# Pool (gpsimd) instruction order in the last head's steps: splitting the output projection weights against normalising attention outputs

A Trainium2 kernel in raw Bass, reviewed for correctness before it was run.

## The reference

~~~python
import math
import jax, jax.numpy as jnp
from jax import lax
import numpy as np
D_MODEL = 1024
BATCH = 1
SEQ = 2048
DEPTH = 1
CHUNK = 64
Q_BLOCK = 128
N_MIXERS = 3
D_FF = 4 * D_MODEL
EPS = 1e-6
A_HEADS = 8
A_HEAD_DIM = D_MODEL // (2 * A_HEADS)
A_V_DIM = 2 * A_HEAD_DIM
POOL_WINDOWS = (2, 4, 8, 16)
POOL_GROUP = D_MODEL // len(POOL_WINDOWS)
C_HEADS = 8
C_HEAD_DIM = D_MODEL // C_HEADS
C_KV_HEADS = 2
IDX_HEADS = 8
IDX_DIM = 64
TOPK_MAX = 256
C_SPLIT_SIZES = (C_HEADS * C_HEAD_DIM, C_KV_HEADS * C_HEAD_DIM, C_KV_HEADS * C_HEAD_DIM,
                 IDX_HEADS * IDX_DIM, IDX_DIM, IDX_HEADS)
C_IN = sum(C_SPLIT_SIZES)
kernel_name = "hybrid_diffattn_pool_dsa_trunk"
def _n_layers_of(mixer):
    return len([i for i in range(DEPTH) if i % N_MIXERS == mixer])
def rms_norm(x, g):
    xf = x.astype(jnp.float32)
    y = xf * lax.rsqrt(jnp.mean(xf * xf, axis=-1, keepdims=True) + EPS)
    return (y * g.astype(jnp.float32)).astype(x.dtype)
def diff_attention(h, w_in, q_g, k_g, lq1, lk1, lq2, lk2, sub_g, w_out, lambda_init):
    B, S, _ = h.shape
    H, Dh = A_HEADS, A_HEAD_DIM
    q, k, v = jnp.split(h @ w_in, 3, axis=-1)
    q = rms_norm(q.reshape(B, S, H, 2, Dh), q_g)
    k = rms_norm(k.reshape(B, S, H, 2, Dh), k_g)
    v = v.reshape(B, S, H, A_V_DIM)
    f32 = jnp.float32
    lam = (jnp.exp(jnp.sum(lq1.astype(f32) * lk1.astype(f32)))
           - jnp.exp(jnp.sum(lq2.astype(f32) * lk2.astype(f32))) + lambda_init)
    nb = S // Q_BLOCK
    qb = q.reshape(B, nb, Q_BLOCK, H, 2, Dh).transpose(1, 0, 2, 3, 4, 5)
    key_chunk = jnp.arange(S) // CHUNK
    scale = Dh ** -0.5
    def block(args):
        qi, bi = args
        q_chunk = (bi * Q_BLOCK + jnp.arange(Q_BLOCK)) // CHUNK
        mask = key_chunk[None, :] <= q_chunk[:, None]
        s = jnp.einsum('bqhmd,bshmd->bhmqs', qi, k).astype(f32) * scale
        s = jnp.where(mask, s, -jnp.inf)
        p = jax.nn.softmax(s, axis=-1)
        pd = (p[:, :, 0] - lam * p[:, :, 1]).astype(v.dtype)
        return jnp.einsum('bhqs,bshe->bqhe', pd, v)
    o = lax.map(block, (qb, jnp.arange(nb)))
    o = o.transpose(1, 0, 2, 3, 4).reshape(B, S, H, A_V_DIM)
    o = rms_norm(o, sub_g) * (1.0 - lambda_init)
    return o.reshape(B, S, H * A_V_DIM) @ w_out
def pool_mixer(h, w_group, scale):
    B, S, D = h.shape
    hf = h.astype(jnp.float32)
    cs = jnp.pad(jnp.cumsum(hf, axis=1), ((0, 0), (1, 0), (0, 0)))
    t = jnp.arange(S)
    outs = []
    for g, w in enumerate(POOL_WINDOWS):
        c = cs[:, :, g * POOL_GROUP:(g + 1) * POOL_GROUP]
        prev = jnp.pad(c, ((0, 0), (w - 1, 0), (0, 0)))[:, :S]
        count = jnp.minimum(t + 1, w).astype(jnp.float32)
        mean = (c[:, 1:] - prev) / count[None, :, None]
        outs.append(mean - hf[:, :, g * POOL_GROUP:(g + 1) * POOL_GROUP])
    pooled = jnp.stack(outs, axis=2).astype(h.dtype)
    y = jnp.einsum('bsgc,gce->bsge', pooled, w_group).reshape(B, S, D)
    return y * scale
def dsa_attention(h, w_in, q_g, k_g, w_out):
    B, S, _ = h.shape
    H, G, Dh = C_HEADS, C_KV_HEADS, C_HEAD_DIM
    R = H // G
    f32 = jnp.float32
    offsets = list(np.cumsum(C_SPLIT_SIZES)[:-1])
    q, k, v, iq, ik, iw = jnp.split(h @ w_in, offsets, axis=-1)
    q = rms_norm(q.reshape(B, S, G, R, Dh), q_g)
    k = rms_norm(k.reshape(B, S, G, Dh), k_g)
    v = v.reshape(B, S, G, Dh)
    iq = iq.reshape(B, S, IDX_HEADS, IDX_DIM)
    iw = iw * (IDX_HEADS ** -0.5)
    topk = min(TOPK_MAX, S // 4)
    nb = S // Q_BLOCK
    qb = q.reshape(B, nb, Q_BLOCK, G, R, Dh).transpose(1, 0, 2, 3, 4, 5)
    iqb = iq.reshape(B, nb, Q_BLOCK, IDX_HEADS, IDX_DIM).transpose(1, 0, 2, 3, 4)
    iwb = iw.reshape(B, nb, Q_BLOCK, IDX_HEADS).transpose(1, 0, 2, 3)
    key_chunk = jnp.arange(S) // CHUNK
    def block(args):
        qi, iqi, iwi, bi = args
        q_chunk = (bi * Q_BLOCK + jnp.arange(Q_BLOCK)) // CHUNK
        admissible = key_chunk[None, :] <= q_chunk[:, None]
        logits = jnp.einsum('bqhd,bsd->bqhs', iqi, ik).astype(f32) * (IDX_DIM ** -0.5)
        score = jnp.einsum('bqh,bqhs->bqs', iwi.astype(f32), jax.nn.relu(logits))
        score = jnp.where(admissible[None], score, -jnp.inf)
        _, idx = lax.top_k(score, topk)
        valid = (idx // CHUNK) <= q_chunk[None, :, None]
        k_sel = jax.vmap(lambda kk, ii: kk[ii])(k, idx)
        v_sel = jax.vmap(lambda vv, ii: vv[ii])(v, idx)
        s = jnp.einsum('bqgrd,bqjgd->bqgrj', qi, k_sel).astype(f32) * (Dh ** -0.5)
        s = jnp.where(valid[:, :, None, None, :], s, -jnp.inf)
        p = jax.nn.softmax(s, axis=-1).astype(v.dtype)
        return jnp.einsum('bqgrj,bqjgd->bqgrd', p, v_sel)
    o = lax.map(block, (qb, iqb, iwb, jnp.arange(nb)))
    o = o.transpose(1, 0, 2, 3, 4, 5).reshape(B, S, H * Dh)
    return o @ w_out
def setup_inputs(seed: int = 0) -> dict:
    key = jax.random.key(seed)
    ks = jax.random.split(key, 24)
    f32 = jnp.float32
    nA, nB, nC = _n_layers_of(0), _n_layers_of(1), _n_layers_of(2)
    def w(k, shape, fan_in, gain=1.0):
        return jax.random.normal(k, shape, f32) * (gain * fan_in ** -0.5)
    def g(k, shape):
        return 1.0 + 0.02 * jax.random.normal(k, shape, f32)
    def lam(k, shape):
        return 0.1 * jax.random.normal(k, shape, f32)
    return {
        "x": jax.random.normal(ks[0], (BATCH, SEQ, D_MODEL), f32),
        "norm1_g": g(ks[1], (DEPTH, D_MODEL)),
        "norm2_g": g(ks[2], (DEPTH, D_MODEL)),
        "a_w_in": w(ks[3], (nA, D_MODEL, 3 * D_MODEL), D_MODEL),
        "a_q_norm_g": g(ks[4], (nA, A_HEAD_DIM)),
        "a_k_norm_g": g(ks[5], (nA, A_HEAD_DIM)),
        "a_lambda_q1": lam(ks[6], (nA, A_HEAD_DIM)),
        "a_lambda_k1": lam(ks[7], (nA, A_HEAD_DIM)),
        "a_lambda_q2": lam(ks[8], (nA, A_HEAD_DIM)),
        "a_lambda_k2": lam(ks[9], (nA, A_HEAD_DIM)),
        "a_subln_g": g(ks[10], (nA, A_V_DIM)),
        "a_w_out": w(ks[11], (nA, A_HEADS * A_V_DIM, D_MODEL), A_HEADS * A_V_DIM, 0.5),
        "b_w_group": w(ks[12], (nB, len(POOL_WINDOWS), POOL_GROUP, POOL_GROUP), POOL_GROUP),
        "b_scale": g(ks[13], (nB, D_MODEL)),
        "c_w_in": w(ks[14], (nC, D_MODEL, C_IN), D_MODEL),
        "c_q_norm_g": g(ks[15], (nC, C_HEAD_DIM)),
        "c_k_norm_g": g(ks[16], (nC, C_HEAD_DIM)),
        "c_w_out": w(ks[17], (nC, C_HEADS * C_HEAD_DIM, D_MODEL), C_HEADS * C_HEAD_DIM, 0.5),
        "mlp_w1": w(ks[18], (DEPTH, D_MODEL, D_FF), D_MODEL),
        "mlp_w2": w(ks[19], (DEPTH, D_FF, D_MODEL), D_FF, 0.5),
    }
def reference(x, norm1_g, norm2_g, a_w_in, a_q_norm_g, a_k_norm_g, a_lambda_q1, a_lambda_k1,
              a_lambda_q2, a_lambda_k2, a_subln_g, a_w_out, b_w_group, b_scale, c_w_in,
              c_q_norm_g, c_k_norm_g, c_w_out, mlp_w1, mlp_w2):
    h = x
    for i in range(DEPTH):
        m, j = i % N_MIXERS, i // N_MIXERS
        u = rms_norm(h, norm1_g[i])
        if m == 0:
            lambda_init = 0.8 - 0.6 * math.exp(-0.3 * i)
            y = diff_attention(u, a_w_in[j], a_q_norm_g[j], a_k_norm_g[j], a_lambda_q1[j],
                               a_lambda_k1[j], a_lambda_q2[j], a_lambda_k2[j], a_subln_g[j],
                               a_w_out[j], lambda_init)
        elif m == 1:
            y = pool_mixer(u, b_w_group[j], b_scale[j])
        else:
            y = dsa_attention(u, c_w_in[j], c_q_norm_g[j], c_k_norm_g[j], c_w_out[j])
        h = h + y
        u = rms_norm(h, norm2_g[i])
        h = h + jnp.square(jax.nn.relu(u @ mlp_w1[i])) @ mlp_w2[i]
    return h
_drawn_inputs = setup_inputs
def setup_inputs(seed=0):
    import zlib
    import numpy as np
    out = dict(_drawn_inputs(seed))
    spreads = {}
    factors = {'norm1_g': 3.651,
     'norm2_g': 4.854,
     'a_q_norm_g': 7.743,
     'a_k_norm_g': 6.673,
     'a_lambda_q1': 5.427,
     'a_lambda_k2': 8.0,
     'a_subln_g': 6.43}
    for name, (base, spread) in spreads.items():
        noise = np.random.default_rng([zlib.crc32(name.encode()), seed]).standard_normal(out[name].shape)
        drawn = base * np.exp(spread * noise) if base else spread * noise
        out[name] = __import__('jax').numpy.asarray(drawn.astype(out[name].dtype))
    for name, factor in factors.items():
        out[name] = (out[name] * factor).astype(out[name].dtype)
    return out
~~~

## The kernel before

This version deadlocked:

~~~text
DeadlockException: Deadlock detected!
simulate(): machine quiescent with 52 timeline(s) still parked — deadlock:
  core 0 I-13160: parked on SemWait { wait: SyncWait { sync_type: semaphore, id: 192, ant_name: Some("multiplied"), wait_mode: sem_ge_imm, wait_value: Some(1), wait_reg: None }, receive_overhead_ns: 11 }
  core 0 I-24637: parked on DeviceAcquire { device: Engine { engine: PE, component: WAIT_STAGE }, role: OTHER, parts: DeviceParts { mask: 65535, mode: 0 } }
  core 0 I-24637: parked on SemWait { wait: SyncWait { sync_type: semaphore, id: 183, ant_name: Some("w_out_lo_set"), wait_mode: sem_ge_imm, wait_value: Some(7), wait_reg: None }, receive_overhead_ns: 29 }
  core 0 I-24638: parked on DeviceAcquire { device: Engine { engine: PE, component: WAIT_STAGE }, role: OTHER, parts: DeviceParts { mask: 65535, mode: 0 } }
  core 0 I-24639: parked on DeviceAcquire { device: Engine { engine: PE, component: WAIT_STAGE }, role: OTHER, parts: DeviceParts { mask: 65535, mode: 0 } }
  core 0 I-24641: parked on DeviceAcquire { device: Engine { engine: PE, component: WAIT_STAGE }, role: OTHER, parts: DeviceParts { mask: 65535, mode: 0 } }
  core 0 I-24642: parked on DeviceAcquire { device: Engine { engine: PE, component: WAIT_STAGE }, role: OTHER, parts: DeviceParts { mask: 65535, mode: 0 } }
  core 0 I-24643: parked on DeviceAcquire { device: Engine { engine: PE, component: WAIT_STAGE }, role: OTHER, parts: DeviceParts { mask: 65535, mode: 0 } }
[cut]
~~~

Parts that the change does not touch are left out, as marked.

~~~python
from contextlib import ExitStack
from dataclasses import dataclass
import concourse.bass as bass
from concourse import mybir
F32 = mybir.dt.float32
F32R = mybir.dt.float32r
BF16 = mybir.dt.bfloat16
ACT = mybir.ActivationFunctionType
ALU = mybir.AluOpType
AX = mybir.AxisListType
P = 128
S, D, DFF = 2048, 1024, 4096
H, DH = 8, 64
HD = 2 * DH
NT = S // P
KT = D // P
HALF = KT // 2
BANK = 512
TPB = BANK // P
EPS = 1e-6
SCALE = DH ** -0.5
LAMBDA_INIT = 0.2
MASKED = -1e30
US = 4
BIG = 8
OUT0 = 4
LEAD = 12
SPLIT_AT = NT - LEAD - 1
TURNED_WITH = ((1,), (2,), (3,), (4, 5), (6,), (7,), (8, 9), (10,), (11,), (12,), (13,), (14,), (15,))
# ... lines 30 to 52 left out
GROUPS = sum(banks_of(t) for t in range(NT))
PIECES = sum(count_of(t) for t in range(NT))
WIDE = sum(count_of(t) for t in range(NT) if count_of(t) > 1)
# ... lines 56 to 82 left out
LAST_USERS = last_users()
# ... lines 84 to 105 left out
TURNS = {what: i for i, what in enumerate(turn_order())}
TURN_LIST = list(TURNS)
CT = 8
CHUNKS = NT // CT
FT = 4
MADE = ("a11", "a12", "s3", "a22", "s2", "s4", "s1")
FACTORS = ("a11", "a12", "s2", "s1", "s3", "s4", "a22")
NP = len(FACTORS)
# ... lines 114 to 136 left out
STAGE, STAGED = stage_places()
Y_STAGE = {11: (4, 0), 12: (6, 0), 13: (4, 1), 14: (6, 1), 15: (2, 1)}
Y_STAGED = {(0, 0): (), (0, 1): (15,), (1, 1): (13, 14), (1, 0): (11, 12)}
def staged_through(t, place):
    return sum(STAGE[i // 2, o][0] == place for i in range(t + 1) for o in made_with(i))
def attention_engines(nc, ctx, x, norm1_g, w_in, q_g, k_g, lambdas, w_out, sub_g, norm2_g, o_dram, u_dram,
                      h_dram, u_ops, at, banks, mlp):
    def sb(name, shape, dt=F32):
        return ctx.enter_context(nc.sbuf_tensor(name, shape, dt))
    def sem(name):
        return ctx.enter_context(nc.semaphore(name))
    u_ring = at("u_ring", [P, US, 2, KT, P], F32R, 0)
    q_hi = at("q_hi", [P, 2, S], F32R, 64)
    q_lo = at("q_lo", [P, 2, S], F32R, 80)
# ... lines 151 to 156 left out
    w_raw = at("w_raw", [P, 4, 2, 3, HD], F32, 160)
    w_hi = at("w_hi", [P, KT, 3 * HD], F32R, 172)
    w_lo = at("w_lo", [P, KT, 3 * HD], F32R, 184)
    w_out_hi = at("w_out_hi", [P, KT, D], F32R, 0)
    w_out_lo = at("w_out_lo", [P, KT, D], F32R, 32)
    w_out_raw = at("w_out_raw", [P, KT, D], F32, 32)
    g2_row = at("g2_row", [P, D], F32, 160)
    o_in = at("o_in", [P, D], F32, 164)
# ... lines 165 to 238 left out
    u_hi_set, u_lo_set = sem("u_hi_set"), sem("u_lo_set")
    u_stored = [sem(f"u_stored{n}") for n in range(US)]
    u_loaded = [sem(f"u_loaded{n}") for n in range(US)]
    w_loaded = [sem(f"w_loaded{n}") for n in range(4)]
    w_hi_set, w_lo_set = sem("w_hi_set"), [sem(f"w_lo_set{n}") for n in range(4)]
# ... lines 244 to 274 left out
    ALL = H * NT
# ... lines 276 to 297 left out
    def pe_project(pe, n, half, quarters=(0, 1)):
        hp, j = split(n)
        if quarters[0] == 0:
# ... lines 301 to 307 left out
            else:
                pe.wait_ge(u_loaded[n % US], 16 * ((n - NT) // US + 1))
        u = u_ring[:, n % US]
        for q in quarters:
            for kt in range(half * HALF + q * 2, half * HALF + q * 2 + 2):
                for part, w in ((0, w_hi), (0, w_lo), (1, w_hi)):
                    last = pe.matmul(proj[:, 0:3 * HD], u[:, part, kt, :], w[:, kt, :],
                                     start=(kt == 0 and part == 0 and w is w_hi),
                                     stop=(kt == KT - 1 and part == 1))
        if quarters[-1] == 1:
            last.then_inc(proj_half, 1)
# ... lines 319 to 567 left out
    def load_u(sp, n):
        sp.wait_ge(proj_half, 2 * (n - US) + 2)
        if n - NT < US:
            sp.wait_ge(u_stored[n % US], 16 * (NT // US))
        sp.dma_start(u_ring[:, n % US].rearrange("p a k r -> p (a k r)").bitcast(F32), u_dram[n % NT])\
          .then_inc(u_loaded[n % US], 16)
    def high_w_out(act, kt):
        act.wait_ge(proj_half, 2 * (ALL - US + kt // 2 + 1))
        act.wait_ge(w_out_loaded[kt // HALF], 16 * HALF)
        act.activation(w_out_hi[:, kt, :], w_out_raw[:, kt, :], ACT.Copy).then_inc(w_out_hi_set, 1)
    def low_w_out(engine, kt):
        engine.wait_ge(w_out_hi_set, kt + 1)
        engine.tensor_tensor(w_out_lo[:, kt, :], w_out_raw[:, kt, :], w_out_hi[:, kt, :].bitcast(F32),
# ... lines 581 to 613 left out
    def pe_turn_o(pe, t):
# ... lines 615 to 618 left out
        for n in range(2):
            wait_slot(pe, "o", t, n)
            for c in range(HALF):
                kt = n * HALF + c
                rows = o_row(t)[:, kt * P:(kt + 1) * P]
                if t >= NT - 2 and kt == KT - 1:
                    pe.wait_ge(o_normed, ALL - NT + t + 1)
                    rows = o_sum[:, t % 2, :]
# ... lines 627 to 644 left out
    def pe_product(pe, t, d, parts=(0, 1)):
# ... lines 646 to 657 left out
        for part in parts:
            for kt in range(part * HALF, part * HALF + HALF):
                if t == 0 and d == 0:
                    pe.wait_ge(w_out_lo_set, kt + 1)
                for o, w in ((ot_hi, w_out_hi), (ot_hi, w_out_lo), (ot_lo, w_out_hi)):
                    last = pe.matmul(product_bank(t, d)[:, 0:BANK], o[:, t % 2, kt * P:(kt + 1) * P], w[:, kt, cols],
                                     start=(kt == 0 and o is ot_hi and w is w_out_hi),
                                     stop=(kt == KT - 1 and o is ot_lo))
        if parts[-1] == 1:
            last.then_inc(multiplied, 1)
# ... lines 668 to 712 left out
        pair = t // 2
        place, uses = STAGE[pair, o]
        sums = {"s3": 1, "s2": 2, "s1": 3, "s4": 4}
        name = MADE[o]
        row = {"a11": u2_bank(t, 0), "a12": u2_bank(t, 1), "a22": u2_bank(t, 1), "s3": sum_row,
               "s1": sum_row, "s2": full[:, 0, :], "s4": full[:, 1, :]}[name]
        if name in sums:
            act.wait_ge(u2_sum_set, 4 * pair + sums[name])
        else:
            act.wait_ge(u2_turned, 2 * t + (1 if name == "a11" else 2))
            if name == "a22":
                act.wait_ge(u2_sum_set, 4 * pair + sums["s2"])
        if uses:
            act.wait_ge(u2_stored[place], 16 * uses)
        elif place < 8:
            act.wait_ge(scored, scores_through(ALL - NT + TPB * (place // 2 + 1) - 1))
        elif place < 11:
            act.wait_ge(p_turned, groups_through(ALL - NT - 1))
            act.wait_ge(combined, ALL - NT)
        else:
            act.wait_ge(multiplied, 2 * NT)
        act.activation(staged(pair, o, 0), by_k(row), ACT.Copy).then_inc(u2_hi_set, 1)
    def act_keep_u2(act, t, n):
        pair = t // 2
        if t == 0 and n == 0:
            act.wait_ge(qk_normed, ALL)
            act.wait_ge(v_lo_set, ALL)
            act.wait_ge(qk_var_set, ALL)
        elif n == 0:
            act.wait_ge(u2_lo_set, NP * pair)
        act.wait_ge(u2_turned, 2 * t + n + 1)
        act.activation(full[:, n, :], u2_bank(t, n), ACT.Copy).then_inc(u2_kept, 1)
    def act_turned_u2(act, t):
        if t % 2 == 0:
            for n in range(2):
                act_keep_u2(act, t, n)
                act_factor(act, t, n)
        else:
            act_factor(act, t, 2)
            act_factor(act, t, 3)
            act.wait_ge(u2_lo_set, NP * (t // 2) + 3)
            act.activation(sum_row, u2_bank(t, 0), ACT.Copy).then_inc(u2_kept, 1)
    def act_sums_u2(act, t):
        if t % 2:
            for o in range(4, NP):
                act_factor(act, t, o)
    def low_factor(dve, t, o):
        pair = t // 2
        name = MADE[o]
        row = {"a11": u2_bank(t, 0), "a12": u2_bank(t, 1), "a22": u2_bank(t, 1), "s3": sum_row,
               "s1": sum_row, "s2": full[:, 0, :], "s4": full[:, 1, :]}[name]
        dve.wait_ge(u2_hi_set, NP * pair + o + 1)
        dve.tensor_tensor(staged(pair, o, 1), by_k(row), staged(pair, o, 0).bitcast(F32), ALU.subtract)\
           .then_inc(u2_lo_set, 1)
    def dve_turned_u2(dve, t):
        pair = t // 2
        if t % 2 == 0:
            for n in range(2):
                low_factor(dve, t, n)
            return
        dve.wait_ge(u2_turned, 2 * t + 1)
        dve.wait_ge(u2_kept, 3 * pair + 2)
        dve.wait_ge(u2_lo_set, NP * pair + 2)
        if pair == 0:
            dve.wait_ge(qk_turned, ALL)
        dve.tensor_tensor(sum_row, full[:, 0, :], u2_bank(t, 0), ALU.subtract).then_inc(u2_sum_set, 1)
        dve.wait_ge(u2_turned, 2 * t + 2)
        dve.wait_ge(u2_sum_set, 4 * pair + 1)
        dve.tensor_tensor(full[:, 0, :], u2_bank(t, 1), sum_row, ALU.subtract).then_inc(u2_sum_set, 1)
        low_factor(dve, t, 2)
        low_factor(dve, t, 3)
        dve.wait_ge(u2_kept, 3 * pair + 3)
        dve.tensor_tensor(sum_row, u2_bank(t, 1), sum_row, ALU.add).then_inc(u2_sum_set, 1)
        dve.wait_ge(u2_sum_set, 4 * pair + 2)
        dve.tensor_tensor(full[:, 1, :], full[:, 1, :], full[:, 0, :], ALU.subtract).then_inc(u2_sum_set, 1)
    def dve_sums_u2(dve, t):
        if t % 2:
            for o in range(4, NP):
                low_factor(dve, t, o)
    def load_lambdas(sp):
        with nc.allow_non_contiguous_dma("lambdas, once"):
            for n, v in enumerate(lambdas):
                sp.dma_start(lam_v[:, n, :], v.to_broadcast([P, DH])).then_inc(consts_loaded, 16)
    def load_gains(sp):
        with nc.allow_non_contiguous_dma("gains, once"):
            for half in range(2):
                sp.dma_start(g_q_raw[half * DH:(half + 1) * DH, :], q_g.rearrange("a d -> d a"))\
                  .then_inc(consts_loaded, 16)
                sp.dma_start(g_k_raw[half * DH:(half + 1) * DH, :], k_g.rearrange("a d -> d a"))\
                  .then_inc(consts_loaded, 16)
            sp.dma_start(g_o_raw[:, :], sub_g.rearrange("a d -> d a")).then_inc(consts_loaded, 16)
    def sync(sp):
        for j in range(2):
            sp.dma_start(x_in[:, j, :], x[j * P:(j + 1) * P, :]).then_inc(x_loaded[j], 16)
        sp.dma_start(g1_row, norm1_g.to_broadcast([P, D])).then_inc(g1_loaded, 16)
        load_weights(sp, 0, (0, 1))
        load_lambdas(sp)
        def store_u(j):
            sp.wait_ge(u_lo_set, j + 1)
            sp.dma_start(u_dram[j], u_ring[:, j % US].rearrange("p a k r -> p (a k r)").bitcast(F32))\
              .then_inc(u_stored[j % US], 16)
        for j in range(2, NT):
            sp.wait_ge(u_normed, j - 1)
            sp.dma_start(x_in[:, j % 2, :], x[j * P:(j + 1) * P, :]).then_inc(x_loaded[j % 2], 16)
            if j == 2:
                load_gains(sp)
            if BIG <= j < BIG + 4:
                load_weights(sp, 1, (j - BIG,))
            store_u(j - 2)
        store_u(NT - 2)
        store_u(NT - 1)
        for a in range(ALL):
            h, j = split(a)
            if NT <= a + LEAD + 3 < ALL:
                load_u(sp, a + LEAD + 3)
            if j == SPLIT_AT + 3 and h + 2 < H:
                load_weights(sp, h + 2, range(4))
            if h == H - 1 and j < 2:
                if j == 0:
                    sp.wait_ge(scored, scores_through(a - 1))
                else:
                    sp.wait_ge(pv_done, groups_through(a - 2))
                for kt in range(j * HALF, (j + 1) * HALF):
                    sp.dma_start(w_out_raw[:, kt, :], w_out[kt * P:(kt + 1) * P, :])\
                      .then_inc(w_out_loaded[j], 16)
            t = output_tile(h, j)
            if t >= 1:
                store_h(sp, t - 1)
            if t >= -1:
                load_o(sp, t + 1)
            if t >= -1:
                load_x(sp, t + 1)
            if t >= 1:
                store_u2(sp, t - 1)
            if a >= 2:
                store_output(sp, a - 2)
        for t in range(NT - OUT0, NT):
            if t == NT - OUT0:
                load_o(sp, NT - 1)
            store_h(sp, t - 1)
            if t + 1 < NT - 1:
                load_o(sp, t + 1)
            if t + 1 < NT:
                load_x(sp, t + 1)
            if t == NT - 3:
                sp.wait_ge(pv_done, groups_through(ALL - 1))
                mlp.load_first_w1(sp)
            store_u2(sp, t - 1)
            if t == NT - 3:
                sp.wait_ge(scored, scores_through(ALL - 1))
                for place in range(11):
                    sp.wait_ge(u2_stored[place], 16 * staged_through(CT - 1, place))
                for n in range(3):
                    mlp.load_u(sp, 0, n)
            if t == NT - 2:
                for place in (0, 2, 4, 6):
                    sp.wait_ge(u2_stored[place], 16 * STAGED[place])
                for n in range(3, 5):
                    mlp.load_u(sp, 0, n)
        store_h(sp, NT - 1)
        for place in (1, 3, 5, 7):
            sp.wait_ge(u2_stored[place], 16 * STAGED[place])
        for n in range(5, NP):
            mlp.load_u(sp, 0, n)
        for par in range(2):
            sp.wait_ge(o_stored[par], 16 * (ALL // 2 - 1))
    def gpsimd(pool):
        pool.memset(ident[:, :], 0.0).then_inc(ident_set, 1)
        pool.wait_ge(ident_set, 1)
        pool.affine_select(out=ident[:, :], in_=ident[:, :], compare_op=ALU.not_equal, fill=1.0,
                           base=0, pattern=[[-1, P]], channel_multiplier=1).then_inc(ident_set, 1)
        pool.memset(minus_half[:, :], -0.5).then_inc(ident_set, 1)
        pool.memset(eps[:, :], EPS).then_inc(ident_set, 1)
        def x_factor(j):
            pool.wait_ge(x_squared, j + 1)
            pool.tensor_tensor(x_var[:, j % 2:j % 2 + 1], x_ss[:, j % 2:j % 2 + 1], eps[:, :], ALU.add)\
                .then_inc(x_var_set, 1)
            pool.wait_ge(x_var_set, j + 1)
            if j >= 2:
                pool.wait_ge(u_normed, j - 1)
            pool.tensor_tensor(x_rs[:, j % 2:j % 2 + 1], x_var[:, j % 2:j % 2 + 1],
                               minus_half[:, 0:1], ALU.pow).then_inc(x_rs_set, 1)
        pool.wait_ge(ident_set, 4)
        x_factor(0)
        x_factor(1)
        low_weights(pool, 0, 0)
        x_factor(2)
        for j in range(LEAD):
            pool_factor_qk(pool, j)
            for t in TURNED_WITH[j + 1]:
                if t + 1 < NT:
                    x_factor(t + 1)
            pool_norm_qk(pool, j)
            low_v(pool, j)
        def small_step(a, n):
            h, j = split(a)
            if j == 0 and a:
                pool_output(pool, a - 2)
                pool_output(pool, a - 1)
            splits = j == SPLIT_AT and h + 1 < H
            if splits:
                low_weights(pool, h + 1, 0)
            if n < ALL:
                pool_factor_qk(pool, n)
                pool_norm_qk(pool, n)
                low_v(pool, n)
            if splits:
                low_weights(pool, h + 1, 2)
            if j:
                pool_output(pool, a - 1)
            if splits:
                low_weights(pool, h + 1, 3)
            if h == H - 1 and 1 <= j <= US:
                low_w_out(pool, 2 * j - 2)
                low_w_out(pool, 2 * j - 1)
            if output_tile(h, j) >= 0:
                pool_factor_h(pool, output_tile(h, j))
        def big_step(a, n):
            h, j = split(a)
            if j > BIG:
                pool_output(pool, a - 2)
            if n < ALL:
                pool_factor_qk(pool, n)
                pool_norm_qk(pool, n)
                low_v(pool, n)
            if output_tile(h, j) >= 0:
                pool_factor_h(pool, output_tile(h, j))
        for a in range(ALL):
            (big_step if a % NT >= BIG else small_step)(a, a + LEAD)
        pool_output(pool, ALL - 2)
        pool_output(pool, ALL - 1)
        for t in range(NT - OUT0, NT - 1):
            pool_factor_h(pool, t)
            if t >= NT - 3:
                mlp.low_first_w1(pool, t - NT + 3)
        pool_factor_h(pool, NT - 1)
    def scalar(act):
        def x_square(j):
            act.wait_ge(x_loaded[j % 2], 16 * (j // 2 + 1))
            if j >= 1:
                act.wait_ge(x_squared, j)
            if j >= 2:
                act.wait_ge(x_var_set, j - 1)
            act.activation(x_junk, x_in[:, j % 2, :], ACT.Square, scale=D ** -0.5,
                           accum_out=x_ss[:, j % 2:j % 2 + 1]).then_inc(x_squared, 1)
        def high_u(j):
            act.wait_ge(u_turned, j + 1)
            if j >= US:
                act.wait_ge(proj_half, 2 * (j - US) + 2)
                act.wait_ge(u_stored[j % US], 16 * (j // US))
            act.activation(u_ring[:, j % US, 0].rearrange("p k r -> p (k r)"),
                           flat[:, (j % 2) * D:(j % 2 + 1) * D], ACT.Copy).then_inc(u_hi_set, 1)
        load_weights(act, 0, (2, 3))
        x_square(0)
        x_square(1)
        act_split_weights(act, 0, (0, 1))
        high_u(0)
        act_split_weights(act, 0, (2, 3))
        act.wait_ge(eps_set, 1)
        for j in range(LEAD):
            for t in TURNED_WITH[j]:
                if t + 1 < NT:
                    x_square(t + 1)
                high_u(t)
            if j == 0:
                act.wait_ge(lam_step, 1)
                act.activation(lam_e[:, :], lam_s[:, :], ACT.Exp).then_inc(lam_step, 1)
                act.activation(g_o[:, :], g_o_raw[:, :], ACT.Copy, scale=1.0 - LAMBDA_INIT)
            act_keep_qkv(act, j)
            act_square_qk(act, j)
            act_v(act, j)
            if j:
                act_turned_qk(act, j - 1)
        high_u(NT - 1)
        def first_step(a, n, nb):
            act_output_low(act, a - 2)
            act_exp(act, a, 0, 0)
            act_turned_p(act, a - 1, 0)
            act_exp(act, a, 1, 0)
            act_square_output(act, a - 2)
            for g in range(1, nb):
                act_turned_p(act, a - 1, g)
            act_norm_output(act, a - 2)
            act_output_low(act, a - 1)
            act_square_output(act, a - 1)
            if n < ALL:
                act_keep_qkv(act, n)
                act_square_qk(act, n)
                act_v(act, n)
            if n - 1 < ALL:
                act_turned_qk(act, n - 1)
        def small_step(a, n, nb):
            h, j = split(a)
            t = output_tile(h, j)
            act_exp(act, a, 0, 0)
            if a:
                act_turned_p(act, a - 1, 0)
            act_exp(act, a, 1, 0)
            for g in range(1, nb):
                act_turned_p(act, a - 1, g)
            if h == H - 1 and j == US:
                high_w_out(act, KT - 2)
                high_w_out(act, KT - 1)
            if t >= 1:
                act_turned_u2(act, t - 1)
            if j == SPLIT_AT and h + 1 < H:
                act_split_weights(act, h + 1, (0, 1))
            if a >= 2:
                act_norm_output(act, a - 2)
            if t >= 1:
                act_sums_u2(act, t - 1)
            if n < ALL:
                act_keep_qkv(act, n)
                act_square_qk(act, n)
                act_v(act, n)
            if n - 1 < ALL:
                act_turned_qk(act, n - 1)
            if a:
                act_output_low(act, a - 1)
                act_square_output(act, a - 1)
            if j == SPLIT_AT and h + 1 < H:
                act_split_weights(act, h + 1, (2, 3))
            if h == H - 1 and 1 <= j < US:
                high_w_out(act, 2 * j - 2)
                high_w_out(act, 2 * j - 1)
            if t >= -1:
                act_turned_o(act, t + 1)
            if t >= 0:
                act_square_h(act, t)
        def big_step(a, n, nb):
            h, j = split(a)
            t = output_tile(h, j)
            np = count_of(j)
            if j > BIG:
                act_output_low(act, a - 2)
            for k in range(np):
                act_exp(act, a, 0, k)
            if n - 1 < ALL:
                act_turned_qk(act, n - 1)
            if j > BIG:
                act_square_output(act, a - 2)
            if t >= 1:
                act_turned_u2(act, t - 1)
            act_turned_p(act, a - 1, 0)
            if nb > 1:
                act_turned_p(act, a - 1, 1)
            act_exp(act, a, 1, 0)
            if n < ALL:
                act_keep_qkv(act, n)
            if nb > 2:
                act_turned_p(act, a - 1, 2)
            act_exp(act, a, 1, 1)
            if nb > 3:
                act_turned_p(act, a - 1, 3)
            if n < ALL:
                act_square_qk(act, n)
                act_v(act, n)
            act_norm_output(act, a - 2)
            if t >= 0:
                act_turned_o(act, t + 1)
            if t >= 1:
                act_sums_u2(act, t - 1)
            if t >= 0:
                act_square_h(act, t)
        for a in range(ALL):
            nb = banks_of((a - 1) % NT) if a else 0
            if a % NT >= BIG:
                big_step(a, a + LEAD, nb)
            elif a and a % NT == 0:
                first_step(a, a + LEAD, nb)
            else:
                small_step(a, a + LEAD, nb)
        act_output_low(act, ALL - 2)
        act_square_output(act, ALL - 2)
        t = NT - OUT0
        act_turned_u2(act, t - 1)
        for g in range(4):
            act_turned_p(act, ALL - 1, g)
        act_norm_output(act, ALL - 2)
        act_sums_u2(act, t - 1)
        act_turned_o(act, t + 1)
        act_output_low(act, ALL - 1)
        act_square_output(act, ALL - 1)
        act_square_h(act, t)
        act_norm_output(act, ALL - 1)
        for t in range(NT - OUT0 + 1, NT):
            act_turned_u2(act, t - 1)
            if t + 1 < NT:
                act_turned_o(act, t + 1)
            act_sums_u2(act, t - 1)
            if t == NT - 2:
                mlp.high_first_w1(act)
            act_square_h(act, t)
    def vector(dve):
        def u_norm(j):
            dve.wait_ge(x_rs_set, j + 1)
            if j >= 2:
                dve.wait_ge(u_turned, j - 1)
            dve.scalar_tensor_tensor(u_nat[:, j % 2, :], x_in[:, j % 2, :], x_rs[:, j % 2:j % 2 + 1],
                                     g1_row, ALU.mult, ALU.mult).then_inc(u_normed, 1)
        def low_u(j):
            dve.wait_ge(u_hi_set, j + 1)
            dve.tensor_tensor(u_ring[:, j % US, 1].rearrange("p k r -> p (k r)"),
                              flat[:, (j % 2) * D:(j % 2 + 1) * D],
                              u_ring[:, j % US, 0].rearrange("p k r -> p (k r)").bitcast(F32),
                              ALU.subtract).then_inc(u_lo_set, 1)
        def lambdas_and_gains():
            dve.wait_ge(consts_loaded, 16 * 9)
            dve.tensor_tensor(lam_w[:, :, :], lam_v[:, 0::2, :], lam_v[:, 1::2, :], ALU.mult)\
               .then_inc(consts_set, 1)
            dve.tensor_scalar(g_q[:, :], g_q_raw[:, :], g_k_raw[:, :], SCALE, ALU.mult, ALU.mult).then_inc(consts_set, 1)
            dve.wait_ge(consts_set, 6)
            dve.tensor_reduce(lam_s[:, :], lam_w[:, :, :], AX.X, ALU.add).then_inc(lam_step, 1)
# ... lines 1126 to 1256 left out
    def tensor(pe):
        def turn_u(j):
            pe.wait_ge(u_normed, j + 1)
            if j >= 2:
                pe.wait_ge(u_lo_set, j - 1)
            for kt in range(KT):
                last = pe.transpose(scores[:, 2 * (j % 2) + kt // TPB, (kt % TPB) * P:(kt % TPB + 1) * P],
                                    u_nat[:, j % 2, kt * P:(kt + 1) * P], ident[:, :])
# ... lines 1265 to 1399 left out
Y_WEIGHTS = NP
WEIGHTS = 2 * NP
SLOTS = 5
NB = DFF // (FT * P)
ITS = CHUNKS * NB
STARTS = (True, True, False, True, False, False, False)
UP_BANKS = (6, 4, 6, 4, 6, 4, 6)
DOWN_BANKS = (0, 4, 0, 4, 0, 4, 0)
QUARTER_OF_Y = ((0, 0), (0, 0), (0, 1), (1, 1), (1, 1), (0, 1), (1, 0))
ADDED_BEFORE = tuple(max((i for i in range(p) if QUARTER_OF_Y[i] == QUARTER_OF_Y[p]), default=None)
                     for p in range(NP))
LAST_ADDED = {quarter: p for p, quarter in enumerate(QUARTER_OF_Y)}
# ... lines 1412 to 1415 left out
ADDS = 2 * NP
# ... lines 1417 to 1436 left out
class Mlp:
    def __init__(self, nc, ctx, at, u_ops, w1):
        def sem(name):
            return ctx.enter_context(nc.semaphore(name))
        self.rows = ctx.enter_context(nc.sbuf_tensor("rows", [P, 6 * HD + 4 * (DH + 1)], F32))
# ... lines 1442 to 1470 left out
def mlp_engines(nc, ctx, h_dram, w1, w2, out, at, banks, mlp, last_tile):
    def sem(name):
        return ctx.enter_context(nc.semaphore(name))
# ... lines 1474 to 1485 left out
    FULL_A = (a11, a12, s2[:, :, :], a21, a11, a12, a22)
# ... lines 1487 to 1876 left out
def build_program(nc, x, norm1_g, norm2_g, a_w_in, a_q_norm_g, a_k_norm_g, a_lambda_q1, a_lambda_k1,
                  a_lambda_q2, a_lambda_k2, a_subln_g, a_w_out, mlp_w1, mlp_w2, out):
    scratch = nc.dram_tensor("rows_scratch", [2, S, D], F32).ap()
    h_dram, o_dram = scratch[0], scratch[1]
    u_dram = nc.dram_tensor("u_scratch", [NT, P, 2 * D], F32).ap()
    u_ops = nc.dram_tensor("u_factors", [CHUNKS, NP, 2, P, TPB, 4 * P], F32).ap()
    PLACE = 196
    base = -(-nc.sbuf_base // 32) * 32
    with ExitStack() as ctx:
        ctx.enter_context(nc.sbuf_tensor("place", [P, PLACE * 256], F32))
        def at(name, shape, dt, kb):
            return nc.alloc_sbuf_tensor_at(name, shape, dt, offset=base + kb * 1024)
        banks = ctx.enter_context(nc.psum_tensor("banks", [P, 8, BANK], F32))
# ... lines 1890 to 1916 left out
_INS = ["x", "norm1_g", "norm2_g", "a_w_in", "a_q_norm_g", "a_k_norm_g", "a_lambda_q1", "a_lambda_k1",
        "a_lambda_q2", "a_lambda_k2", "a_subln_g", "a_w_out", "mlp_w1", "mlp_w2"]
def kernel(**inputs):
# ... lines 1920 to 1924 left out
    for name in _INS:
        a = _np.ascontiguousarray(inputs[name])
        arrays[f"in_{name}"] = a
        args.append(nc.dram_tensor(f"in_{name}", a.shape, mybir.dt.from_np(a.dtype), kind="ExternalInput").ap())
    out = nc.dram_tensor("out", (1, S, D), F32, kind="ExternalOutput").ap()
# ... lines 1930 to 1933 left out
~~~

## The change

The Pool engine makes the low halves of `w_out` during the first steps of the last head, two k-tiles per step. At step `j == US` the output projection of row tile 0 already needs the last two k-tiles, so they are now split at the start of that Pool step, before `pool_output(pool, a - 1)`. This mirrors the Scalar engine, which already makes the matching high halves early in the same step. The late call keeps k-tiles 0 to 5 through `1 <= j < US`.

~~~diff
--- before.py
+++ after.py
@@ -909,8 +909,11 @@
             if j == 0 and a:
                 pool_output(pool, a - 2)
                 pool_output(pool, a - 1)
             splits = j == SPLIT_AT and h + 1 < H
+            if h == H - 1 and j == US:
+                low_w_out(pool, KT - 2)
+                low_w_out(pool, KT - 1)
             if splits:
                 low_weights(pool, h + 1, 0)
             if n < ALL:
                 pool_factor_qk(pool, n)
@@ -921,9 +924,9 @@
             if j:
                 pool_output(pool, a - 1)
             if splits:
                 low_weights(pool, h + 1, 3)
-            if h == H - 1 and 1 <= j <= US:
+            if h == H - 1 and 1 <= j < US:
                 low_w_out(pool, 2 * j - 2)
                 low_w_out(pool, 2 * j - 1)
             if output_tile(h, j) >= 0:
                 pool_factor_h(pool, output_tile(h, j))
~~~

## The check

The check is the build for the chip, then a run in the instruction-level simulator with its race detector on. The run must end, and the outputs must be finite and agree with the reference within bounds. The ways it can end:

A. it passes
B. a data race: two accesses to the same memory (SBUF, PSUM or DRAM) that nothing orders, a PSUM bank conflict among them
C. a semaphore race: a wait that different increments can meet, or an increment or clear that is not ordered with a wait and can change what the wait sees
D. deadlock or hang: instructions wait on each other for ever, whether the build finds the cycle, the simulator stops, or the run times out
E. NaN or inf turns up in an output or on the way
F. wrong values: finite, but they differ from the reference by more than the check allows
G. a read of memory that was never written or still holds another tile's data, or an access out of bounds
H. the build refuses the kernel: no space, an operand or instruction that the hardware rules do not allow, or a check of the builder such as low-precision accumulation
I. the chip stops the program with an error

## The review, before the run

**The cycle being broken.** The report shows PE parked on `w_out_lo_set` >= 7, which is `pe.wait_ge(w_out_lo_set, kt + 1)` at kt = 6 of product (0, 0). Another instruction waits for `multiplied` >= 1, the end of that product. Six low halves were therefore done, and Pool had not issued `low_w_out(6)`.

In the old order at a = 116 (h = 7, j = 4), Pool ran `pool_output(115)` first. Scalar squares output 115 late in the same step, and that needs PE's P·V for 115. If PE places that product first, PE and Pool wait on each other. The new order removes this edge.

**Can Pool now reach and finish k-tiles 6 and 7?** At a = 116, `n = a + LEAD` is 128 = ALL, so no q/k/v work runs, and `splits` is false because h + 1 = H. The first Pool instructions of the step are `low_w_out(6)` and `low_w_out(7)`. They wait only for `w_out_hi_set` >= 7 and 8.

**Does Scalar reach `high_w_out(6)`?** It comes after `act_exp(116, 0, 0)`, `act_turned_p(115, 0)` and `act_exp(116, 1, 0)`, and before any use of output 115.
- It waits for `proj_half` >= 2·(128 − 4 + 3 + 1) = 256. Scalar already consumed projection 127 through `act_keep_qkv` at a = 115.
- It waits for `w_out_loaded[1]` >= 64, from four loads issued at a = 113.
- None of these visible waits needs Pool's step 116.

The open point is PE's order, which is not shown. Scores 116 and the turn of P 115 must both come before part 1 of product (0, 0). If they do not, the same hang returns with Scalar as the blocked link. Scalar's order suggests that they do.

**Counts.** Pool's calls are j = 1: 0, 1; j = 2: 2, 3; j = 3: 4, 5; j = 4: 6, 7. That is eight increments of `w_out_lo_set`, in kt order. Changing the late condition to `j < US` prevents a second split of 6 and 7, which would corrupt the in-place low half. PE's waits run from 1 to 8. In the visible code only Pool increments this semaphore.

**Buffers.**
- `w_out_lo` overlays `w_out_raw` at 32 KB. K-tiles 6 and 7 occupy 56 to 64 KB and stop where `q_hi` begins. Scalar's read of raw is ordered before Pool's in-place write by `engine.wait_ge(w_out_hi_set, kt + 1)`.
- `w_out_hi` k-tiles 6 and 7 overlay `u_ring` slot 3, at 24 to 32 KB. Its last user is n = 127, covered by `proj_half` >= 256.
- Each `low_w_out` is elementwise over matching partitions. The Trainium skill's "GPSIMD Engine Reference" warns about consecutive Pool instructions that read another core's partitions; that does not arise here.

**Moved work.** `pool_output(115)` now follows two subtractions, with its own operands unchanged. Its downstream `act_norm_output(115)` runs in step 117. `pool_factor_h(0)` stays last in Pool's step and follows `act_square_h(0)` at the end of Scalar's step. No visible consumer uses `w_out_lo_set` as a proxy for `pool_output`.

**After the old hang.** Everything past a = 116 went unexercised in the reported run: u2 turning, staged factors, the drain and the MLP handover. The SP order reads consistently. At step a it loads the o row belonging to a − 3, which was stored at the end of step a − 1. Scalar's epilogue order is also consistent. `STAGE`, the turn-slot order and the vector and PE bodies are hidden, so a later cycle or an unordered overlay remains possible.

**Numerics.** The arithmetic is unchanged: `w_out_lo = raw − hi`, with three products per k-tile. No shape, dtype or uninitialised read changes.

The place that deserves the least trust is PE's hidden position of product (0, 0) part 1 relative to scores 116 and the turn of P 115.

A 0.61, B 0.09, C 0.02, D 0.20, E 0.01, F 0.04, G 0.01, H 0.01, I 0.01

Forecast: A

## The result

The version passed the check. It also gave the right result on a Trainium2 chip.

## Why

**What the pair of runs decides.** The earlier version deadlocked with an instruction parked on `w_out_lo_set` >= 7. That wait is `pe.wait_ge(w_out_lo_set, kt + 1)` at kt = 6, guarded by `t == 0 and d == 0`. The waits run upward from 1, so the wait for 6 had been met and k-tile 6 was missing. The new version differs only in where Pool issues k-tiles 6 and 7, and it ends with right values.

**Order on Pool.** `SPLIT_AT` is 16 − 12 − 1 = 3. With a = 16h + j, the last head's `j == US` step is a = 116.
- There `j == 0` is false, `splits` is false because h + 1 = H, and `n` = 128 = ALL.
- So in the old step the only call ahead of `low_w_out(pool, 6)` was `pool_output(pool, a - 1)`, for output 115.
- In the new step nothing of that step stands ahead of it. The instructions of earlier steps and the waits inside `low_w_out` are the same in both versions.

By elimination, the old Pool stream stood at `pool_output(115)`, with `low_w_out(6)` behind it. PE stood at product (0, 0), waiting for that k-tile. Something `pool_output(115)` needs must have depended, directly or through other engines, on that product or on work behind it.

The likely link is Scalar's `act_square_output(act, a - 1)`, late in the same step, fed by PE's P·V product for 115. The body of `pool_output` and PE's step order are not printed, so this link is an inference. The instruction parked on `multiplied` >= 1, whose engine the report does not name, may stand in the chain too.

**Scalar's half.** `low_w_out` waits `engine.wait_ge(w_out_hi_set, kt + 1)`. Scalar issues `high_w_out(act, KT - 2)` at `j == US` after the two `act_exp` calls and `act_turned_p(act, a - 1, 0)`, and before `act_output_low(act, a - 1)`. Its `proj_half` wait is 2·(128 − 4 + 3 + 1) = 256, the total of all projections. The passing run shows that these waits can all be met before product (0, 0) completes.

**In-place split.** `w_out_raw` and `w_out_lo` both start at 32 KB. Pool overwrites the raw values that Scalar reads. The `w_out_hi_set` wait orders Scalar's read before Pool's write, and `w_out_lo_set` orders Pool's write before PE's read.

**Buffer reuse.** `w_out_hi` overlays `u_ring`. K-tiles 6 and 7 fill 24 to 32 KB, which is ring slot 3, last used by projection 127. The `proj_half` wait of 256 covers it.

**Counts.** With `1 <= j < US` the late calls make k-tiles 0 to 5, and the early calls make 6 and 7. That is eight calls in k-tile order.

**A slip that would break it (not run).** If the late condition had stayed `j <= US`, k-tiles 6 and 7 would be split twice. The second pass would subtract the high half from a value that is already the low half, while PE may be reading it.

**What is not settled.** The runs do not show what `pool_output(115)` was waiting on. They also do not show how much room PE's order leaves between P·V for 115 and product (0, 0). For the code after step 116, the evidence is the passing run and the chip run, not a reading.

## On a chip

A simulator pass alone is no proof of how the kernel behaves with real engine and DMA timings; here one run on a Trainium2 chip also gave the right result. The ordering argument rests on the code's waits, while nothing shown compares the simulator's timing with the chip's.

## The review in hindsight

The forecast of A was right. The deciding step was to resolve the conditions at a = 116: "`n = a + LEAD` is 128 = ALL, so no q/k/v work runs, and `splits` is false because h + 1 = H. The first Pool instructions of the step are `low_w_out(6)` and `low_w_out(7)`." Together with the parked value 7, this put the missing k-tile behind a single call, `pool_output(115)`, which the change moves after it.

The review then followed the next link, Scalar's `high_w_out(6)`, and found no visible need for Pool's step 116. It also checked that the late condition was narrowed, so the in-place split is not done twice.

It kept D at 0.20: PE's position of product (0, 0) relative to scores 116 and the turn of P 115 could not be seen, and a later cycle past step 116 remained possible. Those were fair doubts, and the passing run answers them for this version.

## What to carry to other kernels

When a hang report gives a semaphore and a value, work out which increment is missing and which instruction makes it, then evaluate every condition in that engine's trip to see what really stands ahead of it. When a producer is moved earlier, follow its own waits one engine further back, as they may lead into the same cycle. If the moved work is an in-place update, check that the old call is gone for exactly the moved indices.
